# A change to a kernel

A Trainium2 kernel in Tile. Each change is traced through the code before it is run; then its result is given, and at the end why.

## The inputs

From the reference program:

~~~python
D_MODEL = 1024
BATCH = 1
SEQ = 256
DEPTH = 2
N_META = 16
CHUNK = 128
PAD = CHUNK
ROPE_THETA = 10000.0
EPS = 1e-6
LB_FLOOR = 1e-30
RET_HEADS = 4
RET_DK = 128
RET_DV = 256
HG_HEADS = 8
HG_DK = 128
HG_DV = 128
DA_HEADS = 8
DA_DH = 64
DA_DV = 2 * DA_DH
N_BRANCH = 3
BRANCH_WIDTH = 1024
D_FF = 2816
CONV_W = 3
Q_BLOCK = 128
MASK_VALUE = -1e30
RET_QK_W = RET_HEADS * RET_DK
RET_V_W = RET_HEADS * RET_DV
HG_K_W = HG_HEADS * HG_DK
HG_V_W = HG_HEADS * HG_DV
DA_QK_W = DA_HEADS * 2 * DA_DH
DA_V_W = DA_HEADS * DA_DV
IN_SPLITS = (RET_QK_W, RET_QK_W, RET_V_W, RET_V_W, HG_K_W, HG_K_W, HG_V_W, HG_V_W, DA_QK_W, DA_QK_W, DA_V_W, N_BRANCH * D_MODEL)
IN_WIDTH = sum(IN_SPLITS)
F32 = jnp.float32
MLA_HEADS = 4
MLA_Q_RANK = 256
MLA_KV_RANK = 128
MLA_NOPE = 64
MLA_ROPE = 32
MLA_V = 64
CONV_WIDTH = 256
CONV_K = 3
DSA_HEADS = 4
DSA_HEAD_DIM = 64
IDX_HEADS = 8
IDX_DIM = 32
DSA_TOPK_MAX = 256
GLA_HEADS = 4
GLA_DK = 32
GLA_DV = 64
GLA_GATE_RANK = 16
GLA_TAU = 16.0
def setup_inputs(seed=0):
    out = dict(first_inputs(seed))
    for name, value in second_inputs(seed + 1).items():
        if name != "x":
            out[name + "_2"] = value
    return out
def setup_inputs(seed=0):
    import zlib
    import numpy as np
    out = dict(_drawn_inputs(seed))
    spreads = {}
    factors = {'mla_q_norm_g_2': 6.956, 'mla_kv_norm_g_2': 3.991, 'gla_b_gate_2': 2.868}
    for name, (base, spread) in spreads.items():
        noise = np.random.default_rng([zlib.crc32(name.encode()), seed]).standard_normal(out[name].shape)
        drawn = base * np.exp(spread * noise) if base else spread * noise
        out[name] = __import__('jax').numpy.asarray(drawn.astype(out[name].dtype))
    for name, factor in factors.items():
        out[name] = (out[name] * factor).astype(out[name].dtype)
    return out
~~~

## The kernel

This version passes the check below. Parts that the changes do not touch are left out, as marked.

~~~python
import math
from collections import deque
from contextlib import ExitStack
import numpy as np
import concourse.bass as bass
import concourse.tile as tile
from concourse import mybir
from concourse._compat import with_exitstack
F32 = mybir.dt.float32
F32R = mybir.dt.float32r
BF16 = mybir.dt.bfloat16
U8 = mybir.dt.uint8
# ... lines 13 to 16 left out
P = 128
D = 1024
KD = D // P
SEQ = 256
NM = 16
NT = NM + SEQ
DEPTH = 2
DFF = 2816
KF = DFF // P
EPS = 1e-6
# ... lines 27 to 29 left out
BR1 = (1, 2, 0)
# ... lines 31 to 40 left out
for _n, _w in (("cq", 256), ("ckv", 128), ("krope", 32), ("cb", 256), ("cc", 256), ("cx", 256),
               ("dq", 256), ("dk", 64), ("dv", 64), ("iq", 256), ("ik", 32), ("iw", 8),
               ("gq", 128), ("gk", 128), ("gv", 256), ("glr", 16), ("gr", 256), ("gate", 4096)):
# ... lines 44 to 46 left out
def shape_constants():
    f = np.float32
    t = np.arange(NT, dtype=f)
# ... lines 50 to 55 left out
    same = (q[:, None] // NM) == (q[None, :] // NM)
# ... lines 57 to 67 left out
    cols = np.stack([inv2, sg2, even, 1.0 - even], axis=1)
    c1 = np.concatenate([ident, caus, metam, cda, sda, cre, sre, cols], axis=1).astype(f)
# ... lines 70 to 77 left out
    qq = np.arange(SEQ)
    gap = qq[None, :] - k[:, None]
    d0 = np.where(gap[:, None, :] >= 0, np.exp(lg[None, :, None] * np.maximum(gap, 0)[:, None, :]), 0.0) * sc
    dm = np.zeros((P, 2, SEQ))
# ... lines 82 to 89 left out
VECS = (("nmix", "norm_mix_g"), ("nffn", "norm_ffn_g"), ("nfin", "norm_final_g"), ("lb", "hg_lb"),
        ("sub", "da_subln_g"), ("amix", "attn_norm_g_2"), ("affn", "ffn_norm_g_2"), ("afin", "final_norm_g_2"),
# ... lines 92 to 94 left out
for _n, _w in (("nmix", 16), ("nffn", 16), ("nfin", 8), ("lb", 16), ("sub", 2), ("amix", 16), ("affn", 16),
# ... lines 96 to 101 left out
def weight_plan():
    units, chunks = {}, []
    def unit(key, kind, w, nk, cols):
        nf = sum(c[1] for c in cols)
        step = max(1, CHUNK // nf)
        for k0 in range(0, nk, step):
            n = min(step, nk - k0)
            chunks.append((n, nf, [(c[2] if len(c) > 2 else w, k0, n, c[0], c[1]) for c in cols]))
        units.setdefault(key, []).append((kind, nk, nf, -(-nk // step)))
    def feats(key, w, nk, c0, nf, first_k=False):
        c = c0
        while c < c0 + nf:
            wd = 512 if first_k and c == c0 and nf >= 512 else 256
            unit(key, "k" if wd == 512 else "f", w, nk, [(c, wd)])
            c += wd
    for li in range(DEPTH):
        w = ("w_in", li)
        o = dict(rq=0, rk=512, rv=1024, rg=2048, hq=3072, hf=4096, hi=5120, hg=6144, dq=7168, dk=8192, dv=9216, mg=10240)
        for g in range(2):
            for i, nm in enumerate(("hf", "hq", "hi", "hg")):
                feats((li, nm, g), w, KD, o[nm] + 512 * g, 512, first_k=(g == 0 and i == 0))
        for g in range(2):
            for nm in ("dk", "dq", "dv"):
                feats((li, nm, g), w, KD, o[nm] + 512 * g, 512)
        for nm in ("rk", "rq"):
            feats((li, nm, 0), w, KD, o[nm], 512)
        for g in range(2):
            for nm in ("rv", "rg"):
                feats((li, nm, g), w, KD, o[nm] + 512 * g, 512)
        for i, br in enumerate(BR1):
            for b in BR1[i + (i > 0):i + 2]:
                feats((li, "mg", b), w, KD, o["mg"] + 1024 * b, 1024)
            feats((li, "wb", br), ("w_branch", li, br), KD, 0, 1024)
        for i in range(2):
            unit((li, "wo", i), "k", ("w_out", li), KD, [(512 * i, 512)])
        for j in range(KF // 2):
            wf = ("w_ffn_in", li)
            if j == 0:
                unit((li, "fi", j), "k", wf, KD, [(0, 256), (DFF, 256)])
            else:
# ... lines 142 to 145 left out
    for li in range(DEPTH):
        w = ("w_in_2", li)
        o = IN2
        unit((li, "2a"), "k", w, KD, [(o["iq"], 256), (o["cq"], 256)])
        unit((li, "2misc"), "f", w, KD, [(o["krope"], 32), (o["krope"] + 16, 16), (o["krope"], 16), (o["ik"], 40), (o["glr"], 24)])
        unit((li, "2b"), "f", w, KD, [(o["ckv"], 128), (o["dk"], 128)])
# ... lines 152 to 162 left out
        for i, br in enumerate(BR2):
            for b in BR2[i + (i > 0):i + 2]:
                feats((li, "2gate", b), w, KD, o["gate"] + 1024 * b, 1024)
            for c in (0, 512):
                unit((li, "2wb", br), "f", ("w_branch_2", li, br), 2, [(c, 512)])
# ... lines 168 to 179 left out
def lay_out(x):
# ... lines 181 to 183 left out
    for i, (nk, nf, srcs) in enumerate(chunks):
# ... lines 185 to 194 left out
    xt = xt.reshape(KD, P, NT).transpose(1, 0, 2).reshape(P, -1)
    out = {"ws": ws, "xv": np.concatenate(vec + [xt], axis=1), "cvw": conv.reshape(DEPTH, -1, P).transpose(2, 0, 1)}
    return {n: np.ascontiguousarray(v) for n, v in out.items()}
class Stream:
    def __init__(self, tc, src, chunks, raw_pool, hl_pool, raw_bufs, ahead):
        self.tc, self.nc = tc, tc.nc
        self.src, self.chunks = src, chunks
        self.raw_pool, self.hl_pool = raw_pool, hl_pool
        self.raw_bufs, self.ahead = raw_bufs, ahead
        self.raws, self.parts = {}, {}
        self.small = 4
        self.n_dma = self.n_split = self.n_get = 0
    def _dma(self):
# ... lines 208 to 210 left out
        raw = self.raw_pool.tile([P, BLOCK], F32, name="wraw", tag="wraw")
        for j, (nk, nf, _) in enumerate(self.chunks[i:i + 2]):
# ... lines 213 to 220 left out
    def _split(self):
# ... lines 222 to 227 left out
        raw = self.raws.pop(i)
        h = self.hl_pool.tile([P, nk, nf], F32R, name="wh", tag="wh")
        l = self.hl_pool.tile([P, nk, nf], F32R, name="wl", tag="wl")
        self.nc.scalar.activation(h, raw, AF.Copy)
        self.nc.vector.tensor_tensor(l, raw, h.bitcast(F32), ALU.subtract)
# ... lines 233 to 236 left out
    def get(self):
# ... lines 238 to 241 left out
        return self.parts.pop(i)
class Background:
    def __init__(self):
        self.lanes = [deque(), deque(), deque()]
        self.turn = 0
        self.credit = 0.0
    def add(self, g, lane=0, key=None):
# ... lines 249 to 268 left out
    def need(self, *keys):
        def left():
            return [l for l, q in enumerate(self.lanes) if any(k in keys for k, _ in q)]
# ... lines 272 to 275 left out
def kernel_body(ctx: ExitStack, tc: tile.TileContext, a: dict):
    nc = tc.nc
    V, S, T, G = nc.vector, nc.scalar, nc.tensor, nc.gpsimd
    PSUM = bass.MemoryType.PSUM
    const = ctx.enter_context(tc.tile_pool(name="const", bufs=1))
    rawp = ctx.enter_context(tc.tile_pool(name="rawp", bufs=RAWB))
# ... lines 282 to 288 stand in the diff
        return pools["act"].tile(list(shape), dt, name=name, tag="t1", bufs=pools["n1"])
    def sm(name, shape, dt=F32):
        return pools["act"].tile(list(shape), dt, name=name, tag="sm", bufs=24)
    def one(name, shape, dt=F32):
        return pools["act"].tile(list(shape), dt, name=name, tag=name, bufs=1)
    def psm(name, shape):
        return ps_mx.tile(list(shape), F32, name=name, tag="mx")
    tt, ts, stt = V.tensor_tensor, V.tensor_scalar, V.scalar_tensor_tensor
    b1 = ExitStack()
    pools["act"] = b1.enter_context(tc.tile_pool(name="act1", bufs=1))
    xv = const.tile([P, NVEC + KD * NT], F32, name="xv")
    vec, XR = xv[:, 0:NVEC], xv[:, NVEC:].rearrange("p (k t) -> p k t", t=NT)
    c1 = const.tile([P, 3 * P + 4 * NT + 4], F32, name="c1")
    cvw = const.tile([P, DEPTH, 4 * 2 * KF], F32, name="cvw")
    ident = c1[:, 0:P]
    o0 = 3 * P
    cda, sda = c1[:, o0:o0 + NT], c1[:, o0 + NT:o0 + 2 * NT]
    cre, sre = c1[:, o0 + 2 * NT:o0 + 3 * NT], c1[:, o0 + 3 * NT:o0 + 4 * NT]
    ccol = c1[:, o0 + 4 * NT:]
    lmask = const.tile([P, len(LEVELS), P], U8, name="lmask")
    ident_b = const.tile([P, P], BF16, name="ident_b")
    caus_b = const.tile([P, P], BF16, name="caus_b")
    metam_b = const.tile([P, P], BF16, name="metam_b")
# ... lines 312 to 319 stand in the diff
    units, chunks = weight_plan()
    st = Stream(tc, a["ws"], chunks, rawp, hlp, RAWB, AHEAD)
    bg = Background()
    def lin(key, xs, n, evac, nbg=1, each=None, mx=False):
        idx = 0
        for kind, nk, nf, nch in units[key]:
            nft = nf // P
            if kind == "k":
                pss = [ps_lin.tile([P, 512], F32, name="lin", tag="lin") for _ in range(nft)]
                k = 0
                for _ in range(nch):
                    h, l = st.get()
                    for kk in range(h.shape[1]):
                        xh, xl = xs(k)
                        for f in range(nft):
                            hf, lf = h[:, kk, f * P:(f + 1) * P], l[:, kk, f * P:(f + 1) * P]
                            T.matmul(pss[f][:, :n], hf, xh, start=(k == 0), stop=False)
                            T.matmul(pss[f][:, :n], lf, xh, start=False, stop=False)
                            T.matmul(pss[f][:, :n], hf, xl, start=False, stop=(k == nk - 1))
# ... lines 339 to 346 left out
            else:
                chs = [st.get() for _ in range(nch)]
                for f in range(nft):
                    ps = psm("linm", (P, 512)) if mx else ps_lin.tile([P, 512], F32, name="lin", tag="lin")
                    k = 0
                    for h, l in chs:
                        for kk in range(h.shape[1]):
                            xh, xl = xs(k)
                            hf, lf = h[:, kk, f * P:(f + 1) * P], l[:, kk, f * P:(f + 1) * P]
                            T.matmul(ps[:, :n], hf, xh, start=(k == 0), stop=False)
                            T.matmul(ps[:, :n], lf, xh, start=False, stop=False)
                            T.matmul(ps[:, :n], hf, xl, start=False, stop=(k == nk - 1))
# ... lines 359 to 369 left out
            S.preload_act_table_set(LNEXP)
    def sigmoid(pairs):
        act_batch([(o, i, AF.Sigmoid) for o, i in pairs])
    def silu(o, i, last):
        if last:
# ... lines 375 to 387 stand in the diff
    def split(h, l, x):
# ... lines 389 to 436 stand in the diff
        nc.sync.dma_start(xv[:, c:e], a["xv"][:, c:e])
        c = e
        if j < 4:
            st._dma()
    st._split()
# ... lines 442 to 444 left out
    lmf = t4("lmf", shape=(P, len(LEVELS), P))
# ... lines 446 to 448 left out
    for i, t in enumerate((ident_b, caus_b, metam_b)):
        V.tensor_copy(t, c1[:, i * P:(i + 1) * P])
    def rope_tile(out, ps, cR, sR, half, scale, q0=0):
        sw = t1("ropesw", shape=(P, NT - q0))
        out, cR, sR = out[:, q0:], cR[:, q0:], sR[:, q0:]
        for b in range(0, P, 2 * half):
            S.activation(sw[b:b + half], ps[b + half:b + 2 * half], AF.Copy, scale=scale)
            S.activation(sw[b + half:b + 2 * half], ps[b:b + half], AF.Copy, scale=scale)
        stt(out, ps, scale, cR, ALU.mult, ALU.mult)
        tt(sw, sw, sR, ALU.mult)
        tt(out, out, sw, ALU.add)
    def v_natural(vT, name):
        res = t4(name, shape=(P, 2, 4, P))
# ... lines 462 to 467 left out
    def mixer1(li, xp):
        q0 = NM - 2 if li + 1 == DEPTH else 0
        R = xp.R
        xp.normalize()
        S.preload_act_table_set(LNEXP)
        if li:
            h0, h1 = vcol("lb", 0, 8), vcol("lb", 8, 8)
# ... lines 475 to 477 left out
            for i, h in enumerate((h0, h1)):
                tt(lbt[:, i], h, m, ALU.subtract)
# ... lines 480 to 484 left out
            ts(lbt[:, 1], lbt[:, 1], LB_FLOOR, None, ALU.max)
        BH = {b: [None, None] for b in range(3)}
        BL = {b: [None, None] for b in range(3)}
        def new_branch(b, g):
            if BH[b][g] is None:
                BH[b][g] = t4(f"bh{b}{g}", F32R)
                BL[b][g] = t4(f"bl{b}{g}", F32R)
# ... lines 492 to 495 left out
        def hgrn(g, f, k, q, vT, gt):
            hs = range(4)
            m0 = 64 * g
            qf = t4("hqf")
            tt(qf, q, f, ALU.mult)
            at0 = t4("hat0", shape=(P, 4, SEQ))
            at1 = t1("hat1", shape=(P, 4, P))
            eb, ebt, o = {1: f}, t4("heb"), 0
            for s in (2, 4, 8, 16, 32, 64, 128):
                nb = (NT if s <= NM else SEQ) // s
                eb[s] = ebt.rearrange("p h t -> p (h t)")[:, o:o + 4 * nb].rearrange("p (h b) -> p h b", h=4)
                o += 4 * nb
# ... lines 508 to 519 left out
            def update(s):
# ... lines 521 to 523 left out
                nb = (NT - o) // (2 * s)
# ... lines 525 to 579 left out
            for h in hs:
                r0 = m0 + 32 * (h // 2)
# ... lines 582 to 584 left out
            for hp in range(2):
                po = psm("hpo", (P, 2, 2, P))
                r0 = m0 + 32 * hp
# ... lines 588 to 598 left out
        def head_norm(po):
            p, n, w = po.shape
            sq, ms, u, r = t1("fsq", shape=(p, w)), sm("fms", (p, n)), sm("fu", (p, n)), sm("fr", (p, n))
# ... lines 602 to 612 left out
        def finish(dh, dl, x, sg=None, gcol=None):
            if gcol is None:
                o = t1("fg", shape=tuple(x.shape))
                tt(o, x, sg, ALU.mult)
                split(dh, dl, o)
            else:
                S.activation(dh, x, AF.Identity, scale=gcol)
                stt(dl, x, gcol, dh.bitcast(F32), ALU.mult, ALU.subtract)
# ... lines 621 to 692 left out
        def da(g, q, k, vT):
# ... lines 694 to 702 left out
            n0, n1 = NM + P, NT
            W = {}
            def soft(h):
# ... lines 706 to 711 left out
                sums = sm("dsum", (P, 2, 2))
                for m in range(2):
                    r0 = 64 * m
# ... lines 715 to 719 left out
                    for i, sl in enumerate((slice(0, n0), slice(n0, n0 + n1))):
                        V.tensor_reduce(nmx[:, m, i:i + 1], ps[:, sl], AX.X, ALU.max, negate=True)
                        S.activation(p[:, m, sl], ps[:, sl], AF.Exp, bias=nmx[:, m, i:i + 1], accum_out=sums[:, m, i:i + 1])
                V.reciprocal(sums, sums)
                ts(sums[:, 1], sums[:, 1], nlam[:, 0:1], None, ALU.mult)
                for i, sl in enumerate((slice(0, n0), slice(n0, n0 + n1))):
                    ts(w[:, j, sl], p[:, 0, sl], sums[:, 0, i:i + 1], None, ALU.mult)
                    stt(w[:, j, sl], p[:, 1, sl], sums[:, 1, i:i + 1], w[:, j, sl], ALU.mult, ALU.add)
            def flip(hp):
                w = W.pop(hp)
                r0 = 64 * g + 32 * hp
                pm = psm("dpm", (P, SEQ))
                wm = t1("dwm", shape=(P, 2, 2, NM))
                for i in range(2):
                    V.tensor_copy(wm[:, i], w[:, :, i * n0:i * n0 + NM])
                    T.matmul(pm[r0:r0 + 32, i * P:(i + 1) * P], wm[:, i].rearrange("p j t -> p (j t)"), ident,
                             start=True, stop=True)
                wtm = t1("dwtm", shape=(P, 2, SEQ))
                for j in range(2):
                    ts(wtm[r0:r0 + 32, j], pm[r0:r0 + 32], ccol[r0:r0 + 32, 2 + j:3 + j], None, ALU.mult)
# ... lines 740 to 749 left out
            def values(hp, wtm, wts):
                r0 = 64 * g + 32 * hp
                po = psm("dpo", (P, 2, 2, P))
                for j in range(2):
                    h, wt = 2 * hp + j, wts[j]
                    for i in range(2):
# ... lines 756 to 758 left out
                        T.matmul(po[:, i, j], wtm[r0:r0 + 32, j, i * P:(i + 1) * P], dvst[r0:r0 + 32], start=False, stop=True)
# ... lines 760 to 779 left out
        def da_meta():
            p = t1("dmp", shape=(P, 2, P))
            nmx, sums = sm("nmx", (P, 2)), sm("dsum", (P, 2))
            for m in range(2):
                r0 = 64 * m
                ps = psm("dps", (P, P))
                T.matmul(ps, dm["q"][r0:r0 + 64].rearrange("p h t -> p (h t)"),
                         dm["k"][r0:r0 + 64].rearrange("p h t -> p (h t)"), start=True, stop=False)
                T.matmul(ps, ident_b, metam_b, start=False, stop=True)
                V.tensor_reduce(nmx[:, m:m + 1], ps, AX.X, ALU.max, negate=True)
                S.activation(p[:, m], ps, AF.Exp, bias=nmx[:, m:m + 1], accum_out=sums[:, m:m + 1])
            V.reciprocal(sums, sums)
            ts(sums[:, 1:2], sums[:, 1:2], nlam[:, 0:1], None, ALU.mult)
            w = t1("dmw", shape=(P, P))
            ts(w, p[:, 0], sums[:, 0:1], None, ALU.mult)
            stt(w, p[:, 1], sums[:, 1:2], w, ALU.mult, ALU.add)
# ... lines 796 to 803 left out
        for g in range(2):
            q, k, vT = (t4(f"d{n}") for n in ("q", "k", "v"))
            lin((li, "dk", g), xp.xs, NT, lambda i, ps: rope_tile(k[:, i], ps, cda, sda, 32, 1.0), 2)
            if q0:
                G.memset(q[:, :, 0:q0], 0.0)
            lin((li, "dq", g), from_t(xp.xs, q0), NT - q0, lambda i, ps: rope_tile(q[:, i], ps, cda, sda, 32, 0.125, q0), 2)
            run_rows((li, "dv", g), vT, 2)
            bg.add(da(g, q, k, vT), 1, ("d", g))
        bg.add(da_meta(), 1, "dm")
        rq, rk = t4("rq"), t4("rk")
        lin((li, "rk", 0), xp.xs, NT, lambda i, ps: rope_tile(rk[:, i], ps, cre, sre, 64, 1.0), 2)
        if q0:
            G.memset(rq[:, :, 0:q0], 0.0)
        lin((li, "rq", 0), from_t(xp.xs, q0), NT - q0, lambda i, ps: rope_tile(rq[:, i], ps, cre, sre, 64, 1.0, q0), 2)
        rvst = one("rvst", [64, 2, P], F32)
        rsg = one("rsg", [P, 2, 4, NM], F32)
        def ret(g, vT, gt, rcd, rcm):
            vn = v_natural(vT, "rvn")
# ... lines 822 to 830 left out
            for j in range(2):
                V.tensor_copy(kmp[:, j, NM * j:NM * j + NM], rk[:, 2 * g + j, 0:NM])
            pm = psm("rpm", (P, 2, SEQ))
            r0 = 32 * g
            for j in range(2):
                T.matmul(pm[r0:r0 + 32, j], kmp[:, j], rq[:, 2 * g + j, NM:], start=True, stop=True)
            atm = t1("ratm", shape=(P, 2, SEQ))
            tt(atm[r0:r0 + 32], pm[r0:r0 + 32], rcm[r0:r0 + 32, 0:2 * SEQ].rearrange("p (a b) -> p a b", b=SEQ), ALU.mult)
            yield
            for j in range(2):
                h = 2 * g + j
                ps = psm("rps", (P, 3 * P))
                T.matmul(ps[:, 0:SEQ], rk[:, h, NM:NM + P], rq[:, h, NM:], start=True, stop=True)
                T.matmul(ps[:, SEQ:], rk[:, h, NM + P:], rq[:, h, NM + P:], start=True, stop=True)
                at = t1("rat", shape=(P, 3 * P))
                tt(at[:, 0:SEQ], ps[:, 0:SEQ], rcd[:, h], ALU.mult)
                tt(at[:, SEQ:], ps[:, SEQ:], rcd[:, h, 0:P], ALU.mult)
                yield
                po = psm("rpo", (P, 2, 2 * P))
                for i in range(2):
                    T.matmul(po[:, i], at[:, i * P:(i + 1) * P], vn[:, 0, 2 * j:2 * j + 2], start=True, stop=False)
                    if i:
                        T.matmul(po[:, i], at[:, SEQ:], vn[:, 1, 2 * j:2 * j + 2], start=False, stop=False)
                    T.matmul(po[:, i], atm[r0:r0 + 32, j, i * P:(i + 1) * P], rvst[r0:r0 + 32], start=False, stop=True)
# ... lines 855 to 858 left out
        def ret_meta(rcm):
            ps = psm("rps", (P, 64))
            km, qm = t1("rkm", shape=(P, 4, NM)), t1("rqm", shape=(P, 4, NM))
            V.tensor_copy(km, rk[:, :, 0:NM])
            V.tensor_copy(qm, rq[:, :, 0:NM])
            T.matmul(ps[0:64], km.rearrange("p h t -> p (h t)"), qm, start=True, stop=True)
            at = t1("rat", shape=(64, 64))
            tt(at, ps[0:64], rcm[0:64, 2 * SEQ:2 * SEQ + 64], ALU.mult)
# ... lines 867 to 871 left out
            pt = psm("fpt", (P, 2, 4, NM))
            for f in range(2):
                T.transpose(pt[:, f].rearrange("p h t -> p (h t)"), o[:, 0, f * P:(f + 1) * P], ident[0:64, 0:64])
            for g in range(2):
                for f in range(2):
                    dh, dl = (x[0][g].rearrange("p (h f) t -> p h f t", f=2)[:, :, f, 0:NM] for x in (BH, BL))
                    finish(dh, dl, pt[:, f, 2 * g:2 * g + 2], rsg[:, f, 2 * g:2 * g + 2])
            yield
        rcd, rcm = t4("rcd", shape=(P, 4, SEQ)), t4("rcm", shape=(P, 2 * SEQ + 64))
        nc.sync.dma_start(rcd, a["rc"][:, 0:4 * SEQ].rearrange("p (h q) -> p h q", q=SEQ))
        nc.sync.dma_start(rcm, a["rc"][:, 4 * SEQ:])
        for g in range(2):
            vT, gt = t4("rv"), t4("rg")
            run_rows((li, "rv", g), vT, 2)
            run_rows((li, "rg", g), gt, 2, t0=q0)
            act_batch([(gt, gt, AF.Silu)])
            for j in range(2):
                for hf in range(2):
                    V.tensor_copy(rsg[:, hf, 2 * g + j], gt[:, 2 * j + hf, 0:NM])
            bg.add(ret(g, vT, gt, rcd, rcm), 1, ("r", g))
        bg.add(ret_meta(rcm), 1, "rm")
        y = [None, None]
        yH, yL = [None, None], [None, None]
        gates = {}
        def gate(b):
            sig = gates[b] = [t4("mg0"), t4("mg1")]
            def ev_g(i, ps):
                S.activation(sig[i // 4][:, i % 4, q0:], ps, AF.Copy)
                if i == KD - 1:
                    sigmoid([(t[:, :, q0:], t[:, :, q0:]) for t in sig])
            lin((li, "mg", b), from_t(xp.xs, q0), NT - q0, ev_g, 3)
        for bi, b in enumerate(BR1):
            for nb in BR1[bi + (bi > 0):bi + 2]:
                gate(nb)
            sig = gates.pop(b)
            if bi == 0:
                y = [t4("y0"), t4("y1")]
            bg.need(*{1: ("hm",), 2: ("dm",), 0: ("rm",)}[b])
            if bi == 2:
                yH = [t4(f"yh{i}", F32R) for i in range(2)]
                yL = [t4(f"yl{i}", F32R) for i in range(2)]
            def ev_b(i, ps):
                sg, yt = sig[i // 4][:, i % 4, q0:], y[i // 4][:, i % 4, q0:]
                if bi == 0:
                    tt(yt, ps, sg, ALU.mult)
                else:
                    tt(sg, ps, sg, ALU.mult)
                    tt(yt, yt, sg, ALU.add)
# ... lines 920 to 926 stand in the diff
                x = XR[:, j, q0:]
                tt(x, x, ps, ALU.add)
                xp2.tile(j, x)
            lin((li, "wo", i), lambda k: (yH[k // 4][:, k % 4, q0:], yL[k // 4][:, k % 4, q0:]), NT - q0, ev_o)
        return xp2
    def ffn1(li, xp, nxt, last):
        R, n = xp.R, xp.n
        xp.normalize()
        hH = [t4(f"fh{i}", F32R) for i in range(6)]
        hL = [t4(f"fl{i}", F32R) for i in range(6)]
        def conv(ps, ft, first):
            u = ps
            c = t1("cc", shape=(P, n))
            if first:
                u = t1("cu", shape=(P, n))
                tt(u, ps, R, ALU.mult)
            w = cvw[:, li]
            S.activation(c, u, AF.Identity, scale=w[:, 88 + ft:89 + ft], bias=w[:, 132 + ft:133 + ft])
            stt(c[:, 1:], u[:, :n - 1], w[:, 44 + ft:45 + ft], c[:, 1:], ALU.mult, ALU.add)
            stt(c[:, 2:], u[:, :n - 2], w[:, ft:ft + 1], c[:, 2:], ALU.mult, ALU.add)
# ... lines 947 to 961 left out
        t0 = n - SEQ if last else 0
        for i in range(2):
            def ev_o(f, ps):
                j = 4 * i + f
                x = XR[:, j, NM if last else 0:]
# ... lines 967 to 1001 stand in the diff
        pi = t1("pos_i", I32, (P, SEQ))
        psrc = a["positions_2"]
        nc.sync.dma_start(pi, bass.AP(tensor=psrc.tensor, offset=psrc.offset, ap=[[0, P], [1, SEQ]]))
        ang, n, r = (t1(f"pos_{x}", shape=(P, SEQ)) for x in "anr")
        V.tensor_copy(ang, pi)
        ts(ang, ang, ccol[:, 0:1], None, ALU.mult)
        big = 1.5 * 2.0 ** 23
        ts(n, ang, 1.0 / (2 * math.pi), big, ALU.mult, ALU.add)
        ts(n, n, -big, None, ALU.add)
# ... lines 1011 to 1013 left out
        stt(r, n, -c_1, ang, ALU.mult, ALU.add)
        stt(r, n, -c_2, r, ALU.mult, ALU.add)
        stt(r, n, -c_3, r, ALU.mult, ALU.add)
        lim = 3.1415925
        ts(r, r, lim, -lim, ALU.min, ALU.max)
        S.activation(n, r, AF.Sin)
        ts(sin2, n, ccol[:, 1:2], None, ALU.mult)
        stt(r, r, -1.0, r, ALU.mult, ALU.max)
        V.memset(hpi, math.pi / 2)
        S.activation(cos2, r, AF.Sin, scale=-1.0, bias=hpi)
    hpi = const.tile([P, 1], F32, name="hpi")
# ... lines 1025 to 1035 left out
    for li in range(DEPTH):
        nc.sync.dma_start(gup[104:120, li], a["gla_w_gate_up_2"][li])
    N2 = SEQ
# ... lines 1039 to 1042 left out
    def mixer2(li, xp):
        R = xp.R
# ... lines 1045 to 1048 left out
        def rows(dst, scale=1.0):
            def ev(i, ps):
                S.activation(dst[:, i], ps, AF.Copy, scale=scale)
            return ev
        def attention(b, scores, m0, m1, vn):
            for hp in range(2):
                po = psm("apo", (P, N2))
                for j in range(2):
                    h = 2 * hp + j
                    ps = psm("aps", (P, 3 * P))
                    for sl, qs, ks, mk, msl in ((slice(0, P), slice(0, P), slice(0, P), m0, slice(0, P)),
                                                (slice(P, 3 * P), slice(P, N2), slice(0, N2), m1,
                                                 slice(3 * P - m1.shape[-1], 3 * P))):
                        for x, (qt, kt) in enumerate(scores(h)):
                            T.matmul(ps[:, sl], qt[:, qs], kt[:, ks], start=(x == 0), stop=False)
                        T.matmul(ps[:, msl], ident_b, mk, start=False, stop=True)
                    p = t1("ap", shape=(P, 3 * P))
                    nmx, sums = sm("anmx", (P, 2)), sm("asum", (P, 2))
                    for i, sl in enumerate((slice(0, P), slice(P, 3 * P))):
                        V.tensor_reduce(nmx[:, i:i + 1], ps[:, sl], AX.X, ALU.max, negate=True)
                        S.activation(p[:, sl], ps[:, sl], AF.Exp, bias=nmx[:, i:i + 1], accum_out=sums[:, i:i + 1])
                    V.reciprocal(sums, sums)
                    for i, sl in enumerate((slice(0, P), slice(P, 3 * P))):
                        ts(p[:, sl], p[:, sl], sums[:, i:i + 1], None, ALU.mult)
# ... lines 1073 to 1084 left out
        iq, cq = w2("iq"), w2("cq")
        ikr, krr, glw = (t1(n, shape=(P, N2)) for n in ("ikr", "krr", "glw"))
        tab = t1("rtab", shape=(P, 2, N2))
        tt(tab[0:64, 0], cos2[0:64], R[0:64], ALU.mult)
        tt(tab[0:64, 1], sin2[0:64], R[0:64], ALU.mult)
        def ev_a(i, ps):
            tt((iq if i < 2 else cq)[:, i % 2], ps, R, ALU.mult)
        lin((li, "2a"), xp.raw, N2, ev_a)
        xp.norm(1)
        def ev_misc(i, ps):
# ... lines 1095 to 1099 left out
            for q in range(4):
                tt(ikr[32 * q:32 * q + 32], ps[64:96], R[64:96], ALU.mult)
            tt(glw[96:128], ps[96:128], R[96:128], ALU.mult)
# ... lines 1103 to 1106 left out
        def indexer():
# ... lines 1108 to 1111 left out
            ts(iw, pi[:, :, 0:8], 1.0 / 16, None, ALU.mult)
            s0, s1 = t1("is0", shape=(P, P)), t1("is1", shape=(P, N2))
            yield
            for h in range(8):
                r0 = 32 * (h % 4)
                ps = psm("ips", (P, 3 * P))
                qt, kt = iq[r0:r0 + 32, h // 4], ikr[r0:r0 + 32]
# ... lines 1119 to 1122 left out
                for i, (dst, sl) in enumerate(((s0, slice(0, P)), (s1, slice(P, 3 * P)))):
                    if h == 0:
                        ts(dst, rl[:, sl], iw[:, i, h:h + 1], None, ALU.mult)
                    else:
                        stt(dst, rl[:, sl], iw[:, i, h:h + 1], dst, ALU.mult, ALU.add)
# ... lines 1128 to 1130 left out
            for x, dst, n in ((s0, sel0, P), (s1, sel1, N2)):
# ... lines 1132 to 1139 left out
                ts(x, x, low, NEG, ALU.not_equal, ALU.mult)
# ... lines 1141 to 1143 left out
        ckv = t1("ckv", shape=(P, N2))
# ... lines 1145 to 1147 left out
        def ev_b(i, ps):
            if i == 0:
                tt(ckv, ps, R, ALU.mult)
            else:
                for q in range(2):
                    tt(dkr[64 * q:64 * q + 64], ps[0:64], R[0:64], ALU.mult)
                tt(dvT[64:128], ps[64:128], R[64:128], ALU.mult)
        lin((li, "2b"), xp.raw, N2, ev_b, each=lambda: xp.norm(1), mx=True)
        bg.add(indexer(), 0, 'ix')
        qh, ql = w2("mqh", F32R), w2("mql", F32R)
        kh, kl = w2("mkh", F32R, 1), w2("mkl", F32R, 1)
        sq = t1("msq", shape=(P, 2, N2))
        tt(sq, cq, cq, ALU.mult)
        sk = t1("msk", shape=(P, N2))
        tt(sk, ckv, ckv, ALU.mult)
        dq = w2("dq")
        lin((li, "2dq"), xp.raw, N2, lambda i, ps: stt(dq[:, i], ps, 0.125, R, ALU.mult, ALU.mult),
            each=lambda: xp.norm(2), mx=True)
        ms = psm("mms", (P, N2))
        for j in range(2):
            T.matmul(ms, ones[:, 2], sq[:, j], start=(j == 0), stop=(j == 1))
        Rq = rsqrt(ms, (P, N2), "mq")
        ms = psm("mms", (P, N2))
        T.matmul(ms, ones[:, 1], sk, start=True, stop=True)
        Rk = rsqrt(ms, (P, N2), "mk")
        for j in range(2):
            gc = vcol("mq", 2 * li + j)
            S.activation(qh[:, j], cq[:, j], AF.Identity, scale=gc)
            stt(ql[:, j], cq[:, j], gc, qh[:, j].bitcast(F32), ALU.mult, ALU.subtract)
        gc = vcol("mkv", li)
        S.activation(kh[:, 0], ckv, AF.Identity, scale=gc)
        stt(kl[:, 0], ckv, gc, kh[:, 0].bitcast(F32), ALU.mult, ALU.subtract)
        tq = t1("mtq", shape=(P, 2, N2))
# ... lines 1181 to 1186 stand in the diff
        lin((li, "2gqk"), xp.xs, N2, ev_g)
        gv, gr = w2("gv"), w2("gr")
        lin((li, "2gv"), xp.xs, N2, rows(gv))
        lin((li, "2gr"), xp.xs, N2, rows(gr))
        sg = w2("gsig")
        sigmoid([(sg, gr)])
        tt(gr, gr, sg, ALU.mult)
        def gla():
# ... lines 1195 to 1197 left out
            ts(z, pz, vcol("gb", li), None, ALU.add)
            stt(e, z, -1.0, z, ALU.mult, ALU.min)
            S.activation(e, e, AF.Exp)
            S.activation(e, e, AF.Ln, bias=1.0)
            stt(z, z, 0.0, e, ALU.min, ALU.subtract)
# ... lines 1203 to 1210 left out
            ts(sb[:, 0:N2], z, 1.0 / 16, None, ALU.mult)
            S.activation(eb[:, 0:N2], sb[:, 0:N2], AF.Exp)
            o, nb = 0, N2
            while nb > 2:
                sv = sb[:, o:o + nb].rearrange("p (b c) -> p b c", c=2)
                tt(sb[:, o + nb:o + nb + nb // 2], sv[:, :, 0], sv[:, :, 1], ALU.add)
                o, nb = o + nb, nb // 2
            S.activation(eb[:, N2:o + nb], sb[:, N2:o + nb], AF.Exp)
# ... lines 1219 to 1224 left out
            for s in (1, 2, 4, 8, 16, 32, 64):
# ... lines 1226 to 1242 left out
                nb = N2 // s
                ev = eb[:, o:o + nb].rearrange("p (b c) -> p b c", c=2)
                o += nb
                for x, a0, c in ((gk, 0, 1), (qf, s, 0)):
                    xv = x.rearrange("p (b c) -> p b c", c=2 * s)[:, :, a0:a0 + s]
                    tt(xv, xv, ev[:, :, c:c + 1].to_broadcast([P, nb // 2, s]), ALU.mult)
# ... lines 1249 to 1255 left out
            for hp in range(2):
# ... lines 1257 to 1268 left out
                ms = psm("gms", (P, N2))
                T.matmul(ms, bo64, s_, start=True, stop=True)
                r = rsqrt(ms, (P, N2), "gr")
                stt(o, o, vcol("gn", li), r, ALU.mult, ALU.mult)
# ... lines 1273 to 1276 left out
        def ev_q(i, ps):
            if i < 2:
                stt(qn[:, i], ps, msc, Rq, ALU.mult, ALU.mult)
# ... lines 1280 to 1316 left out
        def ev_cb(i, ps):
            y = t1("cy", shape=(P, N2))
            wc = [vcol("cw", 6 * li + 2 * j + i) for j in range(3)]
            u = cx[:, i]
            ts(y, u, wc[2], None, ALU.mult)
            stt(y[:, 1:], u[:, :N2 - 1], wc[1], y[:, 1:], ALU.mult, ALU.add)
            stt(y[:, 2:], u[:, :N2 - 2], wc[0], y[:, 2:], ALU.mult, ALU.add)
# ... lines 1324 to 1327 left out
        gates = {}
        def gate(b):
            sig = gates[b] = [w2("mg") for _ in range(4)]
            def ev_gate(i, ps):
                S.activation(half(sig, i), ps, AF.Copy)
                if i == KD - 1:
                    sigmoid([(t, t) for t in sig])
            lin((li, "2gate", b), xp.xs, N2, ev_gate, 2)
        for bi, b in enumerate(BR2):
            for nb in BR2[bi + (bi > 0):bi + 2]:
                gate(nb)
            sig = gates.pop(b)
            if bi == 0:
                y = [w2("y") for _ in range(4)]
            bg.need(b)
            if bi == 3:
                yH = [w2("yh", F32R) for _ in range(4)]
                yL = [w2("yl", F32R) for _ in range(4)]
            def ev_br(i, ps):
                sg, yt = half(sig, i), half(y, i)
                if bi == 0:
                    tt(yt, ps, sg, ALU.mult)
                else:
                    tt(sg, ps, sg, ALU.mult)
                    tt(yt, yt, sg, ALU.add)
# ... lines 1353 to 1359 stand in the diff
                tt(X(j), X(j), ps, ALU.add)
                xp2.tile(j, X(j))
            lin((li, "2wo", i), lambda k: (half(yH, k), half(yL, k)), N2, ev_o)
        return xp2
    gat = con2.tile([P, 4, 3, P], F32, name="gat")
# ... lines 1365 to 1369 left out
    class Output:
        def __init__(self):
            self.acc = t1("nacc", shape=(P, N2))
            self.pt = {}
            self.po = [[psm(f"po{i}{j}", (P, 4, P)) for j in range(2)] for i in range(2)]
        def tile(self, j, x):
            if j == 0:
                S.activation(self.acc, x, AF.Square)
            else:
                sq = t1("xsq", shape=(P, N2))
                S.activation(sq, x, AF.Square)
                tt(self.acc, self.acc, sq, ALU.add)
            xg = t1("xg", shape=(P, N2))
            S.activation(xg, x, AF.Identity, scale=vcol("afin", j))
            for i in range(2):
                T.transpose(self.po[i][j // 4][:, j % 4], xg[:, i * P:(i + 1) * P], ident)
        def finish(self):
            ms = ps_lin.tile([P, 512], F32, name="oms", tag="lin")
            for i in range(2):
                T.matmul(ms[:, i:i + 1], self.acc[:, i * P:(i + 1) * P], ones[:, 0, 0:1], start=True, stop=True)
            r = rsqrt(ms[:, 0:2], (P, 2), "or", lambda n, shape: sm(n, shape))
            for i in range(2):
                for j in range(2):
                    v = t1("ot")
                    if j:
                        S.activation(v, self.po[i][j], AF.Identity, scale=r[:, i:i + 1])
                    else:
                        ts(v, self.po[i][j].rearrange("p a c -> p (a c)"), r[:, i:i + 1], None, ALU.mult)
                    nc.sync.dma_start(a["out"][0, i * P:(i + 1) * P, 512 * j:512 * j + 512], v)
    def ffn2(li, xp, nxt):
        R = xp.R
# ... lines 1401 to 1403 left out
        for j in range(KF // 2):
            gs = {}
            def ev(i, ps):
                if i < 2:
                    g = t1("fg", shape=(P, N2))
                    if j < 2:
                        tt(g, ps, R, ALU.mult)
                    silu(g, g if j < 2 else ps, 2 * j + i == KF - 1)
                    gs[i] = g
                else:
# ... lines 1414 to 1416 left out
                    if j < 2:
                        tt(u, u, R, ALU.mult)
# ... lines 1419 to 1421 left out
        for i in range(2):
            def ev_o(f, ps):
                j = 4 * i + f
                tt(X(j), X(j), ps, ALU.add)
                nxt.tile(j, X(j))
            lin((li, "2fo", i), lambda k: (half(hH, k), half(hL, k)), N2, ev_o)
# ... lines 1428 to 1434 stand in the diff
    import concourse.bacc as bacc
    from concourse.bass_utils import run_bass_kernel_spmd
    nc = bacc.Bacc("TRN2", target_bir_lowering=False, num_devices=1)
    arrays, args = {}, {}
    inputs = {n: np.asarray(v) for n, v in inputs.items()}
# ... lines 1440 to 1446 left out
    args["out"] = nc.dram_tensor("out_0_dram", (1, SEQ, D), F32, kind="ExternalOutput").ap()
# ... lines 1448 to 1451 left out
~~~

## The check

Each version is built for the chip and then run in the instruction-level simulator with its race detector on. The run must end, and the outputs must be finite and agree with the reference within bounds. A version can fail by a data race, a semaphore race, a deadlock, NaN or inf, wrong values, a read of memory that it has not written, or a refusal by the build. The simulator fills memory that was never written with NaN and refuses most reads of bytes that still belong to an earlier tile. Tile gives a tile its slot at its first write; tiles of one tag take their slots in the order in which the code first writes them, while other ready work may be reordered; a deadlock over slots is found when the kernel is built.

## Change 1, to the kernel above

~~~diff
--- before.py
+++ after.py
@@ -282,7 +282,7 @@
     hlp = ctx.enter_context(tc.tile_pool(name="hlp", bufs=HLB))
     ps_lin = ctx.enter_context(tc.tile_pool(name="ps_lin", bufs=4, space=PSUM))
     ps_mx = ctx.enter_context(tc.tile_pool(name="ps_mx", bufs=4, space=PSUM))
-    pools = {"n4": 23, "n1": 7}
+    pools = {"n4": 19, "n1": 7}
     def t4(name, dt=F32, shape=(P, 4, NT)):
         return pools["act"].tile(list(shape), dt, name=name, tag="t4", bufs=pools["n4"])
     def t1(name, dt=F32, shape=(P, 512)):
@@ -312,8 +312,10 @@
     ones = const.tile([P, 3, P], F32, name="ones")
     for i, v in enumerate((D, P, 256)):
         V.memset(ones[:, i], 1.0 / v)
-    eps = const.tile([P, 1], F32, name="eps")
-    V.memset(eps, EPS)
+    eps = const.tile([P, 2], F32, name="eps")
+    V.memset(eps[:, 0:1], EPS)
+    V.memset(eps[:, 1:2], EPS * EPS)
+    xraw = [const.tile([P, KD, NT], F32R, name=f"xraw{x}") for x in "hl"]
     def vcol(name, i, w=1):
         c = VCOL[name] + i
         return vec[:, c:c + w]
@@ -375,13 +377,13 @@
             act_batch([(o, i, AF.Silu)])
         else:
             S.activation(o, i, AF.Silu)
-    def rsqrt(ms, shape, name, pool=t1):
+    def rsqrt(ms, shape, name, pool=t1, add=EPS):
         u = pool(name + "u", shape=shape)
         r0 = pool(name + "r0", shape=shape)
         r = pool(name + "r", shape=shape)
-        S.activation(u, ms, AF.Ln, bias=eps[:shape[0]])
+        S.activation(u, ms, AF.Ln, bias=eps[:shape[0], 0:1] if add == EPS else eps[:shape[0], 1:2])
         S.activation(r0, u, AF.Exp, scale=-0.5)
-        stt(u, ms, EPS, r0, ALU.add, ALU.mult)
+        stt(u, ms, add, r0, ALU.add, ALU.mult)
         stt(u, u, -0.5, r0, ALU.mult, ALU.mult)
         stt(r, u, 1.5, r0, ALU.add, ALU.mult)
         return r
@@ -389,48 +391,74 @@
         S.activation(h, x, AF.Copy)
         tt(l, x, h.bitcast(F32), ALU.subtract)
     class XPrep:
-        def __init__(self, gname, gi, n):
-            self.g, self.gi, self.n = gname, gi, n
+        def __init__(self, cols, n):
+            self.g, self.n = cols, n
             self.per = 4 if n > SEQ else 2
-            mk = t4 if n > SEQ else t1
-            self.h = [mk(f"xh{i}", F32R, (P, self.per, n)) for i in range(KD // self.per)]
-            self.l = [mk(f"xl{i}", F32R, (P, self.per, n)) for i in range(KD // self.per)]
-            self.h2 = self.l2 = None
             self.acc = t1("xacc", shape=(P, n))
             self.x = []
             self.R = None
+            self.done = 0
+        def square(self, acc, j, x, **kw):
+            if j == 0:
+                S.activation(acc, x, AF.Square, **kw)
+            else:
+                sq = t1("xsq", shape=(P, self.n))
+                S.activation(sq, x, AF.Square, **kw)
+                tt(acc, acc, sq, ALU.add)
         def tile(self, j, x):
             self.x.append(x)
-            gc = vcol(self.g, self.gi * KD + j)
             h, l = self.raw(j)
-            S.activation(h, x, AF.Identity, scale=gc)
-            stt(l, x, gc, h.bitcast(F32), ALU.mult, ALU.subtract)
-            if j == 0:
-                S.activation(self.acc, x, AF.Square)
-            else:
-                sq = t1("xsq", shape=(P, self.n))
-                S.activation(sq, x, AF.Square)
-                tt(self.acc, self.acc, sq, ALU.add)
+            S.activation(h, x, AF.Identity, scale=self.g[j])
+            stt(l, x, self.g[j], h.bitcast(F32), ALU.mult, ALU.subtract)
+            self.sums(j, x)
+        def mean(self, acc):
+            ms = psm("xms", (P, self.n))
+            T.matmul(ms, ones[:, 0], acc, start=True, stop=True)
+            return ms
+        def sums(self, j, x):
+            self.square(self.acc, j, x)
             if j == KD - 1:
-                ms = psm("xms", (P, self.n))
-                T.matmul(ms, ones[:, 0], self.acc, start=True, stop=True)
-                self.R = rsqrt(ms, (P, self.n), "xr", t1)
+                self.R = rsqrt(self.mean(self.acc), (P, self.n), "xr", t1)
         def normalize(self):
             mk = t4 if self.n > SEQ else t1
             self.h2 = [mk(f"xn{i}", F32R, (P, self.per, self.n)) for i in range(KD // self.per)]
             self.l2 = [mk(f"xm{i}", F32R, (P, self.per, self.n)) for i in range(KD // self.per)]
-            self.done = 0
         def norm(self, n):
             for j in range(self.done, min(KD, self.done + n)):
                 u = t1("xnu", shape=(P, self.n))
-                stt(u, self.x[j], vcol(self.g, self.gi * KD + j), self.R, ALU.mult, ALU.mult)
+                stt(u, self.x[j], self.g[j], self.R, ALU.mult, ALU.mult)
                 split(*self.xs(j), u)
                 self.done += 1
         def raw(self, k):
-            return self.h[k // self.per][:, k % self.per], self.l[k // self.per][:, k % self.per]
+            return xraw[0][:, k, 0:self.n], xraw[1][:, k, 0:self.n]
         def xs(self, k):
             return self.h2[k // self.per][:, k % self.per], self.l2[k // self.per][:, k % self.per]
-    xp = XPrep("nmix", 0, NT)
+    class XPrep2(XPrep):
+        def __init__(self, g1, g2, n):
+            both = const.tile([P, KD], F32, name="gboth")
+            for j in range(KD):
+                tt(both[:, j:j + 1], g1[j], g2[j], ALU.mult)
+            super().__init__([both[:, j:j + 1] for j in range(KD)], n)
+            self.g1 = g1
+            self.acc, self.acc2 = (const.tile([P, n], F32, name=f"xacc{i}") for i in range(2))
+            self.means = [const.tile([P, n], F32, name=f"xmean{i}") for i in range(2)]
+        def sums(self, j, x):
+            self.square(self.acc, j, x)
+            self.square(self.acc2, j, x, scale=self.g1[j])
+            if j == KD - 1:
+                m1, m2 = self.means
+                ts(m1, self.mean(self.acc), 1.0, None, ALU.mult)
+                stt(m2, m1, EPS, self.mean(self.acc2), ALU.mult, ALU.add)
+        def finish(self):
+            m1, m2 = self.means
+            self.R = rsqrt(m2, (P, self.n), "xr", t1, EPS * EPS)
+        def scale_x(self):
+            r = rsqrt(self.means[0], (P, self.n), "xr", t1)
+            for x, g in zip(self.x, self.g1):
+                stt(x, x, g, r, ALU.mult, ALU.mult)
+    def gains(name, li):
+        return [vcol(name, li * KD + j) for j in range(KD)]
+    xp = XPrep(gains("nmix", 0), NT)
     c = 0
     for j in range(0, KD, 2):
         e = NVEC + (j + 2) * NT
@@ -920,7 +948,7 @@
                 if bi == 2:
                     split(yH[i // 4][:, i % 4, q0:], yL[i // 4][:, i % 4, q0:], yt)
             lin((li, "wb", b), lambda k: (BH[b][k // 4][:, k % 4, q0:], BL[b][k // 4][:, k % 4, q0:]), NT - q0, ev_b, 3)
-        xp2 = XPrep("nffn", li, NT - q0)
+        xp2 = XPrep(gains("nffn", li), NT - q0)
         for i in range(2):
             def ev_o(f, ps):
                 j = 4 * i + f
@@ -967,35 +995,18 @@
                 tt(x, x, ps, ALU.add)
                 nxt.tile(j, x)
             lin((li, "fo", i), lambda k: (hH[k // 4][:, k % 4, t0:n], hL[k // 4][:, k % 4, t0:n]), n - t0, ev_o)
-    class FinalNorm:
-        def __init__(self, n):
-            self.n = n
-            self.acc = const.tile([P, n], F32, name="nacc")
-        def tile(self, j, x):
-            if j == 0:
-                S.activation(self.acc, x, AF.Square)
-            else:
-                sq = t1("xsq", shape=(P, self.n))
-                S.activation(sq, x, AF.Square)
-                tt(self.acc, self.acc, sq, ALU.add)
     for li in range(DEPTH):
         xp2 = mixer1(li, xp)
         last = li + 1 == DEPTH
-        xp = FinalNorm(SEQ) if last else XPrep("nmix", li + 1, NT)
+        xp = XPrep2(gains("nfin", 0), gains("amix", 0), SEQ) if last else XPrep(gains("nmix", li + 1), NT)
         ffn1(li, xp2, xp, last)
     b1.close()
-    pools["n1"] = 46
+    pools["n1"] = 37
     con2 = ctx.enter_context(tc.tile_pool(name="con2", bufs=1))
     pools["act"] = ctx.enter_context(tc.tile_pool(name="act2", bufs=1))
     def X(j):
         return XR[:, j, NM:]
-    ms = psm("xms", (P, SEQ))
-    T.matmul(ms, ones[:, 0], xp.acc, start=True, stop=True)
-    R = rsqrt(ms, (P, SEQ), "xr")
-    xp = XPrep("amix", 0, SEQ)
-    for j in range(KD):
-        stt(X(j), X(j), vcol("nfin", j), R, ALU.mult, ALU.mult)
-        xp.tile(j, X(j))
+    xp.finish()
     cos2 = const.tile([P, SEQ], F32, name="cos2")
     sin2 = const.tile([P, SEQ], F32, name="sin2")
     def rotary_tables():
@@ -1181,6 +1192,8 @@
         msc = 96.0 ** -0.5
         stt(tq[:, 0], cos2, msc, Rq, ALU.mult, ALU.mult)
         stt(tq[:, 1], sin2, msc, Rq, ALU.mult, ALU.mult)
+        if li == 0:
+            xp.scale_x()
         gq, gk = (t1(n, shape=(P, N2)) for n in ("gq", "gk"))
         def ev_g(i, ps):
             S.activation((gq, gk)[i], ps, AF.Copy, scale=(32.0 ** -0.5, 1.0)[i])
@@ -1353,7 +1366,7 @@
                 if bi == 3:
                     split(half(yH, i), half(yL, i), yt)
             lin((li, "2wb", b), lambda k: (CH[b][:, k], CL[b][:, k]), N2, ev_br, 2)
-        xp2 = XPrep("affn", li, N2)
+        xp2 = XPrep(gains("affn", li), N2)
         for i in range(2):
             def ev_o(f, ps):
                 j = 4 * i + f
@@ -1428,7 +1441,7 @@
     for li in range(DEPTH):
         xp2 = mixer2(li, xp)
         last = li + 1 == DEPTH
-        xp = Output() if last else XPrep("amix", li + 1, N2)
+        xp = Output() if last else XPrep(gains("amix", li + 1), N2)
         ffn2(li, xp2, xp)
     xp.finish()
 def kernel(**inputs):
~~~

### Trace

1. Hunks in order.
- `pools = {"n4": 23, ...}` becomes 19: four fewer slots of tag "t4" in act1.
- `eps` becomes [P, 2], and two const F32R tiles `xraw` of [P, 8, 272] appear.
- `rsqrt` gains `add`, which selects the eps column.
- `XPrep` takes gain columns, writes raw halves into `xraw` instead of t4/t1 tiles, and sets `done` in `__init__`.
- `XPrep2` folds two norms into one. It owns const tiles gboth, xacc0/1 and xmean0/1.
- The constructor calls change, `FinalNorm` goes, `n1` goes from 46 to 37, and `xp.finish()` replaces the in-place final norm.
- `scale_x()` is added in `mixer2` for `li == 0`.

2. Is the folded norm the same function? The old code formed y = x·g1·R1 with R1 = (m1+EPS)^-1/2, then y·g2·R2. mean(y²) is mean(g1²x²)/(m1+EPS). So R1·R2 = (mean(g1²x²) + EPS·m1 + EPS²)^-1/2. The code has `stt(m2, m1, EPS, self.mean(self.acc2), ALU.mult, ALU.add)`, and `finish` passes `EPS * EPS` as `add`. Both the Ln bias column 1 and the Newton step use it. The values agree.

3. Are the operands of those lines legal? `ts(m1, self.mean(self.acc), ...)` has one PSUM input and writes SBUF. The `stt` for m2 has m1 in SBUF and one PSUM tensor. The Trainium skill's PSUM page allows one tensor input from PSUM, so both are within it. `scale=self.g1[j]` is a [P,1] pointer, as ScalarE takes. Closed.

4. Does `scale_x` overwrite X before something still needs the unscaled x? `norm` reads `self.x[j]` with the combined gain. `lin((li, "2gqk"), xp.xs, N2, ev_g)` follows `scale_x` with no `each`, and it reads all eight xs tiles. Only `gq, gk` and `ev_g` stand between, so every `norm` precedes `scale_x`. X then holds x·g1·r, the residual that the old loop stored. The residual add at "2wo" comes later. Closed.

5. Is `xraw` overwritten while still read? In `mixer1`, `xp2.tile` writes `xraw` during "wo", and the printed lins after the da projections read `xp.xs`, not `xp.raw`. Tile orders writes after earlier reads on the same tile. In the last layer n is 258, and `xraw[0][:, k, 0:self.n]` stays inside 272. XPrep2 uses 256. Closed.

6. Who sets `R` for XPrep2? `sums` leaves `R` None, and `xp.finish()` runs after act2 opens and before `mixer2` takes `R = xp.R`. `eps` column 1 has its own memset. The const means are written in `ffn1`. No unwritten read is found.

7. Is 19 enough for "t4"? The old raw tiles held 2 h and 2 l, which matches the cut of 4. The cut is only safe if at no moment more than 19 t4 tiles, the raw tiles left out, must be live together. Take the first write of y0 in `mixer1`, at `bi == 0`, with BR1 = (1, 2, 0).
- `for nb in BR1[bi + (bi > 0):bi + 2]` gives BR1[0:2] = (1, 2). Each `gate` makes `[t4("mg0"), t4("mg1")]`: 4 tiles. Gate 1's are read in this trip's `ev_b`, gate 2's in the next.
- `normalize` makes xn0, xn1, xm0, xm1 by t4, because n = 272 > 256: 4 tiles. Gate 0 is computed only at `bi == 1` (BR1[2:3]), from `xp.xs`, so all 4 live.
- Branch 1 is done: `bg.need` asks for "hm". `new_branch` gives BH and BL for g = 0, 1 by t4: 4 tiles, read by this "wb" lin.
- Branch 2 is read at the next trip. If its background work is complete it holds 4 t4 tiles; if it has not begun, its inputs q, k, v for two g hold 6.
- Branch 0 is likewise. Complete it holds 4. Unstarted it holds rq, rk, two rv, two rg, rcd and rcm, which is 8. With only `ret_meta` left it holds 4 plus rq, rk, rcm, which is 7.

8. Least total before y0: 4 + 4 + 4 + 4 + 4 = 20, so y0 is the 21st and y1 the 22nd. Old: 22 ≤ 23, consistent with that version passing, and the old raw tiles are already dead here. New: 20 > 19 before y0 is written at all.

9. Could partly finished background work hold less than 4 for a branch? One finished g of branch 2 leaves 2 BH/BL tiles plus the other g's q, k, v: 5. For branch 0 a finished g = 0 leaves 2 plus rq, rk, rv, rg, rcd, rcm: 8. Neither falls below 4.

10. Could a slot be freed by reordering? The xs tiles free after gate 0's matmuls. Their PSUM results are evacuated into gate 0's own mg tiles, whose first write comes after y0 in tag order, and `ps_lin` has 4 buffers for 8 features. BH[1] frees only after all 8 "wb" features, whose evacuations write y0 and y1. Gate 1's mg0 frees only after `tt(yt, ps, sg, ALU.mult)`, which writes y0. BH of 2 and 0 free after later wb lins. Thus y0, or an earlier tile in that tag order, waits on a slot that only work behind it can free.

11. Could the omitted lines reduce this? Lines 492-495 follow the printed `new_branch` and are not shown. The printed allocations are t4 tiles, and no printed line takes them from elsewhere.

12. The n1 cut of nine tiles against eight raw tiles, also less xacc in one stage, cannot be totalled from the printed lines. SBUF growth is small: xraw's 17,408 bytes equal the four t4 slots of 4,352 bytes, leaving about 3 KiB of new const. The total cannot be formed.

13. Weighing: the arithmetic, operands and ordering of the new norm close. The slot count does not: in the first `mixer1` the "t4" tag needs at least 21 simultaneous tiles at y0 with 19 slots. This holds on every schedule and would be met while building. Forecast: a deadlock over t4 slots.

Verdict before the run: it deadlocks (chance of passing: 12 in 100).

### Result

The version deadlocked.

~~~text
DeadlockException: Deadlock detected!
Tile mg0_4097 (needed by I-4134, InstActivation from kernel.py::927) is waiting for a slot of tag 't4' of pool 'act1' (bufs=19); all of that tag's slots are held by bh00_3895, bh10_1583, bh11_2415, bh20_2656, bh21_3226, bl00_3896, bl10_1584, bl11_2416, bl20_2657, bl21_3227, rcd_3479, rcm_3480, rg_3740, rk_2903, rq_2902, xm0_166, xm1_167, xn0_164, xn1_165.
Tile lin_4377 (needed by I-4378, InstMatmult from kernel.py::358) is waiting for a slot of tag 'lin' (without tag= or offset=, a tile's tag is its name) of pool 'ps_lin' (bufs=4); all of that tag's slots are held by lin_4109, lin_4171, lin_4244, lin_4307.
Tile wh_4429 (needed by I-4431, InstActivation from kernel.py::231) is waiting for a slot of tag 'wh' (without tag= or offset=, a tile's tag is its name) of pool 'hlp' (bufs=5); all of that tag's slots are held by wh_4103, wh_4234, wh_4238, wh_4367, wh_4371.
Tile wraw_4375 (needed by I-4376, InstDMACopy from kernel.py::219) is waiting for a slot of tag 'wraw' (without tag= or offset=, a tile's tag is its name) of pool 'rawp' (bufs=3); all of that tag's slots are held by wraw_4037, wraw_4107, wraw_4242.
If the tiles on a line above must be live at the same time, raise bufs= for their tag or give some of them another tag.
  line 1461, in kernel: with tile.TileContext(nc) as tc:
~~~

## Trying a fix

Steps 7 and 8 found it: tag t4 is short by the cut to 19, and mg0 meets this before y0. The listed nineteen include bh00 and bl00. Branch 0's four F32R halves fit the idle xraw, restoring the demand that the cut assumed.

~~~diff
--- before.py
+++ after.py
@@ -514,4 +514,5 @@
         BH = {b: [None, None] for b in range(3)}
         BL = {b: [None, None] for b in range(3)}
+        BH[0], BL[0] = ([x[:, 0:4], x[:, 4:8]] for x in xraw)
         def new_branch(b, g):
             if BH[b][g] is None:
~~~

Four halves leave t4, so y1 makes 18 of 19 once the ret work ends. At mg0 seventeen stay held; the ret work likely takes its rvn before mg1, then frees its inputs. Raw reads precede ret, and xp2 overwrites xraw only after branch 0's wb matmuls, which Tile orders. Left-out new_branch lines and the n1 cut to 37 remain risks; the total SBUF is unchanged. Chance of passing: 70 in 100.

The patched version passed the check.

The run confirms that 19 slots suffice once branch 0's halves use `xraw`, and that `n1` = 37 and the space hold; it was not run on a chip. The patch cures the fault and keeps the whole change. It adds waits on `xraw` between raw halves and branch 0, which Tile orders. That `rvn` comes before mg1, and that raw reads precede ret, rested partly on left-out lines; no run showed either order separately.

## Why change 1 failed

The rule comes from the code: all "t4" tiles share `bufs=pools["n4"]`, so when all of that tag's slots are held, a tile's first write waits until one is released. Before the change there were 23 slots. The raw tiles that it moved out were already dead at the gates, so that peak lost four slots and no tile.

On a chip. The build stops while the instructions are being ordered, so no program exists and nothing reaches a chip.

The trace in hindsight. Steps 7, 8 and 10 decided it: the count of four gate tiles, four normalized tiles and three branches gives 20, more than 19.

The build stopped earlier than y0, at `mg0`, which step 10's "or an earlier tile in that tag order" covers. Branch 0 held seven there, a half-finished state between the cases of steps 7 and 9.

Step 11 rested on left-out lines; the message settles it by listing the bh and bl tiles under 't4' of 'act1'. The arithmetic of steps 2 to 6 and the `n1` question of step 12 were not reached by the failing build; the patched version, which leaves those lines alone, passed with them.

To carry over. When a change cuts a tag's slots by the number of tiles it moves elsewhere, count the tag's tiles that must be live together, unfinished background work included, and compare that count with the new number of slots. A moved tile lowers the count only at moments when it was alive.
